# A change to a kernel

A Trainium2 kernel in raw Bass. Each change is traced through the code before it is run; then its result is given, and at the end why.

## The inputs

From the reference program:

~~~python
D_MODEL = 1024
BATCH = 1
SEQ = 1024
DEPTH = 1
GRID_W = 64
CTX_LEN = 256
HY_WIDTH = 512
HY_ORDER = 2
HY_COLS = (HY_ORDER + 1) * HY_WIDTH
S5_WIDTH = 512
S5_GROUP = 16
S5_GROUPS = S5_WIDTH // S5_GROUP
S5_STATE = 64
MIX_WIDTH = HY_WIDTH + S5_WIDTH
IN_COLS = HY_COLS + S5_WIDTH
SHORT_CONV = 3
POS_EMB_DIM = 33
FILTER_WIDTH = 64
FILTER_OUT = HY_ORDER * 2 * HY_WIDTH
DECAY_FAST = 0.3
DECAY_SLOW = 1.5
DECAY_TARGET = 1e-2
N_EXPERTS = 16
EXPERT_FF = 2816
CAPACITY_FACTOR = 2
N_MOD = 6
NORM_EPS = 1e-6
kernel_name = "hybrid_hyena_s5_ec_dit_block"
~~~

The reference program's inputs, by name, type and shape:

~~~text
x: float32 [1, 1024, 1024]
c: float32 [1, 1024]
ctx: float32 [1, 256, 1024]
c_ctx: float32 [1024]
mod_w: float32 [1, 1024, 6144]
mod_b: float32 [1, 6144]
norm1_g: float32 [1, 1024]
norm2_g: float32 [1, 1024]
w_in: float32 [1, 1024, 2048]
w_out: float32 [1, 1024, 1024]
conv_w: float32 [1, 3, 1536]
conv_b: float32 [1, 1536]
hy_w1: float32 [1, 33, 64]
hy_b1: float32 [1, 64]
hy_freq: float32 [1, 2, 64]
hy_w2: float32 [1, 64, 64]
hy_b2: float32 [1, 64]
hy_w3: float32 [1, 64, 2048]
hy_b3: float32 [1, 2048]
hy_bias: float32 [1, 2, 512]
s5_lam_re: float32 [1, 2, 32, 64]
s5_lam_im: float32 [1, 2, 32, 64]
s5_log_step: float32 [1, 2, 32]
s5_b_re: float32 [1, 2, 32, 64, 16]
s5_b_im: float32 [1, 2, 32, 64, 16]
s5_c_re: float32 [1, 2, 32, 16, 64]
s5_c_im: float32 [1, 2, 32, 16, 64]
s5_d: float32 [1, 512]
s5_glu_w: float32 [1, 512, 512]
s5_glu_b: float32 [1, 512]
router_w: float32 [1, 1024, 16]
ex_w_gate: float32 [1, 16, 1024, 2816]
ex_w_up: float32 [1, 16, 1024, 2816]
ex_w_down: float32 [1, 16, 2816, 1024]
final_g: float32 [1024]
~~~

## The kernel

This version passes the check below. Parts that the changes do not touch are left out, as marked.

~~~python
import math
from contextlib import ExitStack
import concourse.bass as bass
import numpy as np
from concourse import mybir
F32 = mybir.dt.float32
F32R = mybir.dt.float32r
I32 = mybir.dt.int32
U32 = mybir.dt.uint32
ALU = mybir.AluOpType
ACT = mybir.ActivationFunctionType
AX = mybir.AxisListType
P = 128
D = 1024
# ... lines 15 to 17 left out
KD = D // P
# ... lines 19 to 22 left out
NG, NP, NH = 32, 64, 16
# ... lines 24 to 29 left out
NE, FF, CAP = 16, 2816, 128
# ... lines 31 to 33 left out
TURN = 6.2831845
INV_TURN = 1.0 / (2.0 * math.pi)
NEXP = 2 * (T + 1)
LAGS = (2 * T - 1) * NH
# ... lines 38 to 43 stand in the diff
    tp = np.concatenate([np.arange(0, HALF, 2), np.arange(1, HALF, 2)]).astype(np.float64)
    out = {}
    def tiles(m):
        return m.reshape(4, P, -1).transpose(1, 0, 2)
# ... lines 48 to 52 left out
    quarter = [2 * np.pi * np.outer(4 * low + r, low + 0.5) / (2 * SEQ) for r in range(4)]
# ... lines 54 to 73 left out
class Links:
    def __init__(self, eng, sem):
        self.eng, self.sem, self.n = eng, sem, 0
    def __call__(self, ins):
        self.n += 1
        ins.then_inc(self.sem, 1)
        self.eng.wait_ge(self.sem, self.n)
def bcast(ap, shape):
    return ap.unsqueeze(len(shape) - 1).to_broadcast(shape)
class Core:
    def __init__(self, nc, ctx, ins, consts, out):
        self.nc, self.ctx, self.i, self.c, self.out = nc, ctx, ins, consts, out
        self.base = -(-nc.sbuf_base // 32) * 32
        self.arena = ctx.enter_context(nc.sbuf_tensor("arena", [P, 206 * 256], F32))
        self.ps = ctx.enter_context(nc.psum_tensor("psum", [P, 8, 512], F32))
        a = self.arena
        kb = 256
        def at(first, n, start=0):
            return a[:, int((start + first) * kb):int((start + first) * kb) + int(n * kb)]
        self.at = at
# ... lines 94 to 106 left out
        self.rstd = small[:, 384:400]
# ... lines 108 to 123 left out
        self.mod_d = dram("scratch_mod", 4, D)
        self.x1_d, self.x2_d = dram("scratch_x1", P, 8, HY), dram("scratch_x2", P, HQ, SEQ)
        self.z_u = nc.dram_tensor("scratch_u", (S5W, T, CH), F32).ap()
        self.z_y = nc.dram_tensor("scratch_y", (S5W, T, XCH), F32).ap()
# ... lines 128 to 133 stand in the diff
        self.stage_sems.append(self.nc.alloc_semaphore(name=name))
        return self.stage_sems[-1]
    def end_stage(self):
        if self.stage_sems:
# ... lines 138 to 140 left out
def prepare(k):
    nc, ps = k.nc, k.ps
    NC = 2 * PAIRS
    QA = 4
    NU, NSLOT = 24, 3
# ... lines 146 to 161 left out
    silu_c = k.at(136, 1).rearrange("p (k m) -> p k m", k=KD)
    sel = k.at(137, 1)[:, 0:P]
    acc = k.at(138, 2)
    bd = k.at(144, 2).rearrange("p (r c w h) -> p r c w h", r=2, c=2 * QA, w=2)
# ... lines 166 to 172 left out
    ep, et, ot = (k.at(166.5 + 8 * i, 8).rearrange("p (r d a n) -> p r d a n", r=2, d=2, a=QA) for i in range(3))
# ... lines 174 to 185 left out
    cneg = par[:, 512:1024].rearrange("p (c h) -> p c h", c=NC)
    wmod = k.i["mod_w"].rearrange("l (k p) n -> p (l k) n", p=P)
    loaded, ready, turned, silu, colsd, hload, hmm, hready, sine, sload, rload, spread, sturned, bturned, brawd, ctd, bbd = (
        k.sem("a_" + n) for n in ("rows", "const", "turned", "silu", "cols", "hload", "hmm", "hready", "sine", "sload", "rload", "spread",
# ... lines 190 to 197 stand in the diff
    dmm, cp, done = (k.sem("d_" + n) for n in ("mm", "cp", "done"))
# ... lines 199 to 205 stand in the diff
        e = slice(first[d], first[d] + T)
        shape = [P, QA, T, NH]
        pr, pi = bcast(pre[:, cols, e], shape), bcast(pim[:, cols, e], shape)
        cr, ci = (x[:, cols, :].unsqueeze(2).to_broadcast(shape) for x in (cre, cim))
# ... lines 210 to 219 left out
    with nc.Block() as block:
        @block.sync
        def _(sp):
# ... lines 223 to 225 left out
            def unit(u):
                c4, kk = divmod(u, 8)
                if u >= NSLOT:
                    sp.wait_ge(used, u - NSLOT + 1)
                sp.dma_start(wbuf[:, u % NSLOT], wmod[:, kk, c4 * 2 * D:(c4 + 1) * 2 * D]).then_inc(wgot[u % NSLOT], 16)
            def bias(c4):
                if c4 == 1:
                    sp.wait_ge(ready, 9)
                else:
                    sp.wait_ge(tr, 1)
# ... lines 236 to 238 left out
            def row_out(c4):
                sp.wait_ge(ev, c4 + 1)
# ... lines 241 to 247 left out
            def spec_out(i):
                order, g = divmod(i, 2)
                sp.wait_ge(done, 6 * i + 6)
                for s in (1, 0):
                    sp.dma_start(k.spec_d[order, 2 * s + g], spec[i][:, s].rearrange("p a c -> p (a c)")).then_inc(sput[s], 16)
# ... lines 253 to 271 left out
            for r, name in enumerate(("s5_b_re", "s5_b_im")):
                sp.dma_start(raw[32 * r:32 * r + 32, :], k.i[name][0].rearrange("d (a w) p h -> (d a) (w p h)", w=2)).then_inc(rload, 16)
            for r, name in enumerate(("s5_c_re", "s5_c_im")):
# ... lines 275 to 303 left out
            spec_out(1)
            for u in range(21, NU):
                unit(u)
            hyb(1)
# ... lines 308 to 317 stand in the diff
            nc.gpsimd.memset(k.ones, 1.0).then_inc(ready, 1)
            pool.wait_ge(ready, 1)
            nc.gpsimd.memset(hid2[FW:FW + 1, :], 1.0).then_inc(ready, 1)
            pool.wait_ge(ready, 2)
            nc.gpsimd.memset(bd, 0.0).then_inc(ready, 1)
# ... lines 323 to 330 left out
            def tables(q):
                if q:
                    pool.wait_ge(put_out, 16 * q)
                    pool.wait_ge(lmm, q)
                for d in range(2):
                    table(nc.gpsimd, link, ot, q, d, ct[:, 0], ct[:, 1], (1, T + 1), -1, pt[:, 0:512], pt[:, 512:1024])
                nc.gpsimd.memset(pt[:, 0:1], 0.0).then_inc(otd, 1)
                pool.wait_ge(otd, q + 1)
                pool.dma_start(k.s5_out[q], ot.rearrange("p r d a n -> p (r d a n)")).then_inc(put_out, 16)
# ... lines 340 to 342 left out
            pool.wait_ge(put_out, 64)
        @block.tensor
        def _(pe):
            def unit(u):
                c4, kk = divmod(u, 8)
                pe.wait_ge(wgot[u % NSLOT], 16 * (u // NSLOT + 1))
                if kk == 0 and c4:
                    pe.wait_ge(ev, c4)
                for g in range(4):
                    last = nc.tensor.matmul(ps[32 * g:32 * g + 32, 4, :], silu_c[:, kk, :], wbuf[:, u % NSLOT, g * 512:(g + 1) * 512], start=kk == 0, stop=kk == KD - 1)
                last.then_inc(used, 1)
# ... lines 354 to 391 left out
            def quarter(q):
                pe.wait_ge(afree, q // 2 + 1)
                pe.wait_ge(epd, q + 1)
                for i in range(4):
                    r, d = divmod(i, 2)
                    if i >= 2 or q:
                        pe.wait_ge(sev, 5 * q + max(i - 1, 0))
                    for a in range(QA):
                        last = nc.tensor.transpose(ps[:, 6 + i % 2, a * P:(a + 1) * P], ep[:, r, d, a, :], k.ident)
                    last.then_inc(str_, 1)
                pe.wait_ge(otd, q + 1)
                pe.wait_ge(bdd, q + 1)
                pe.wait_ge(sev, 5 * q + 3)
                o = [ps[32 * a:32 * a + 32, 6, 0:LAGS] for a in range(QA)]
                lhs = lambda r, d, a: bd[:, r, d * QA + a].rearrange("p w h -> p (w h)")
                for r in range(2):
                    for a in range(QA):
                        nc.tensor.matmul(o[a][:, 0:112], lhs(r, 1, a), ot[:, r, 1, a, NH:P], start=r == 0, stop=r == 1)
                for i, (r, d) in enumerate(((0, 0), (1, 0), (0, 1), (1, 1))):
# ... lines 411 to 416 left out
                last.then_inc(lmm, 1)
# ... lines 418 to 452 left out
            pe.wait_ge(ev, 1)
            for b in range(4):
                last = nc.tensor.transpose(ps[:, 3, b * P:(b + 1) * P], mod_rows[:, 0, b * P:(b + 1) * P], k.ident)
            last.then_inc(tr, 1)
# ... lines 457 to 474 left out
            pe.wait_ge(sev, 10)
# ... lines 476 to 495 left out
        def _(act):
            act.dma_start(w1, k.i["hy_w1"][0]).then_inc(hload, 16)
            act.dma_start(feats, k.c["feats_t"]).then_inc(hload, 16)
            for i, src in enumerate((k.i["hy_b1"], k.i["hy_b2"], k.i["hy_freq"][0, 0:1], k.i["hy_freq"][0, 1:2])):
                act.dma_start(vec[:, i:i + 1], src.rearrange("l n -> n l")).then_inc(hload, 16)
# ... lines 501 to 504 left out
            def sine_of(layer):
                act.wait_ge(hready, layer + 1)
                nc.scalar.activation(hid2[0:FW, :], hid1, ACT.Sin, scale=TURN).then_inc(sine, 1)
# ... lines 508 to 513 left out
            def total(order):
                act.wait_ge(summed, 8 * order + 8)
                nc.scalar.activation(acc, ps[:, 5, :], ACT.Copy).then_inc(accd, 1)
            def tokens(n):
                src = k.i["x"][0, (n - 2) * P:(n - 1) * P, :] if n >= 2 else k.i["ctx"][0, n * P:(n + 1) * P, :]
                if n >= 2:
                    act.wait_ge(ss, n - 1)
                act.dma_start(xin[:, n % 2, :], src).then_inc(xgot[n % 2], 16)
            def squares(*tiles):
                for n in tiles:
                    act.wait_ge(xgot[n % 2], 16 * (n // 2 + 1))
                    nc.scalar.activation(xin[:, n % 2, :], xin[:, n % 2, :], ACT.Square, accum_out=k.rstd[:, n:n + 1]).then_inc(ss, 1)
                for n in tiles:
                    if n + 2 < TOK // P:
                        tokens(n + 2)
            def half_of(i):
# ... lines 530 to 532 left out
                nc.scalar.activation(half[:, (i // 3) % 2, :], ps[:, 1, :], ACT.Copy).then_inc(cp, 1)
            def quarter(q):
                for i in range(4):
                    r, d = divmod(i, 2)
                    act.wait_ge(str_, 4 * q + i + 1)
                    if q and i == 0:
                        act.wait_ge(put_in, 16 * q)
                    nc.scalar.activation(et[:, r, d], ps[:, 6 + i % 2, :].rearrange("p (a n) -> p a n", a=QA), ACT.Copy).then_inc(sev, 1)
                act.wait_ge(sev, 5 * q + 4)
                act.dma_start(k.s5_in[q], et.rearrange("p r d a n -> p (r d a n)")).then_inc(put_in, 16)
                act.wait_ge(lmm, q + 1)
                if q:
                    act.wait_ge(put_lw, 16 * q)
                nc.scalar.activation(lw, ps[:, 6, 0:LAGS], ACT.Copy).then_inc(sev, 1)
                act.wait_ge(sev, 5 * q + 5)
                act.dma_start(k.s5_local[QA * q:QA * q + QA].rearrange("a w n -> (a w) n"), lw).then_inc(put_lw, 16)
# ... lines 549 to 551 left out
            nc.scalar.activation(k.at(178.5, 4), ps[:, 2:4, :].rearrange("p b n -> p (b n)"), ACT.Copy).then_inc(brawd, 1)
            act.wait_ge(aready, 1)
            nc.scalar.activation(dt, lt[:, 64:96], ACT.Exp).then_inc(adone, 1)
            for j in range(8):
                absolute(0, j)
                if j == 2:
                    act.wait_ge(aready, 2)
                    nc.scalar.activation(sc[0], sc[0], ACT.Exp).then_inc(adone, 1)
                if j == 4:
                    act.wait_ge(aready, 3)
                    nc.scalar.activation(sc[1], sc[1], ACT.Sin, scale=TURN)
                    nc.scalar.activation(sc[2], sc[2], ACT.Sin, scale=TURN).then_inc(adone, 1)
                if j == 6:
                    act.wait_ge(used, 8)
                    nc.scalar.activation(mod_rows[:, 0, :], ps[:, 4, :], ACT.Copy).then_inc(ev, 1)
# ... lines 567 to 575 left out
            tokens(0)
            tokens(1)
# ... lines 578 to 584 left out
            half_of(18)
            squares(6, 7)
            half_of(21)
            squares(8, 9)
# ... lines 589 to 596 stand in the diff
            def hidden(layer):
                dve.wait_ge(hmm, layer + 1)
                z = ps[0:FW, 6:8, :].rearrange("p b n -> p (b n)")
                link(ts(hid0, z, vec[:, layer:layer + 1], vec[:, 4 + layer:5 + layer], ALU.add, ALU.mult))
# ... lines 601 to 626 left out
            def mod_row(c4):
                dve.wait_ge(used, 8 * c4 + 8)
                dve.wait_ge(biasin[c4 % 2], 64)
                r = mod_rows[:, c4 % 2, :]
                tt(r, ps[:, 4, :], r, ALU.add).then_inc(ev, 1)
# ... lines 632 to 639 left out
            def odd(i):
# ... lines 641 to 643 left out
                if group in (1, 2) and s < 3:
                    dve.wait_ge(sput[s - 1], 16 * group)
# ... lines 646 to 658 left out
            def states_table(q, d):
                if q:
                    dve.wait_ge(str_, 4 * q)
                table(nc.vector, link, ep, q, d, bbar[:, 0], bbar[:, 1], (T + 2, 0), 1, t3, t4)
                if d:
                    nc.vector.tensor_copy(t3[:, 0:1], t4[:, 0:1]).then_inc(epd, 1)
            def diagonals(q):
                if q:
                    dve.wait_ge(lmm, q)
                else:
                    dve.wait_ge(ready, 3)
                for w in range(2):
                    p = slice(NP * w, NP * w + NP)
                    for r in range(2):
                        src = bbar[p, r].rearrange("p (d a) h -> p d a h", d=2)[:, :, QA * q:QA * q + QA, :]
                        dst = bd[p, r].rearrange("p (d a) w h -> p d a w h", d=2)[:, :, :, w, :]
                        last = nc.vector.tensor_copy(dst, src)
                last.then_inc(bdd, 1)
            def steps0():
                dve.wait_ge(adone, 1)
# ... lines 679 to 681 left out
                tt(sc[0], bcast(xr, [P, NC, NEXP]), e, ALU.mult).then_inc(aready, 1)
                link(tt(sc[1], bcast(tau, [P, NC, NEXP]), e, ALU.mult))
                link(ts(sc[2], sc[1], 0.25, None, ALU.add))
            def steps1():
# ... lines 686 to 688 left out
                ts(w0, tau, float(T), None, ALU.mult).then_inc(aready, 1)
                dve.wait_ge(aready, 3)
# ... lines 691 to 693 left out
            def steps2():
                dve.wait_ge(adone, 3)
# ... lines 696 to 724 left out
            def modulation_columns():
                dve.wait_ge(tr, 1)
# ... lines 727 to 745 left out
            nc.vector.tensor_copy(q0, lt[:, 64:96]).then_inc(aready, 1)
# ... lines 747 to 805 left out
            r = k.rstd[:, 0:TOK // P]
            ts(r, r, 1.0 / D, EPS, ALU.mult, ALU.add).then_inc(mean, 1)
            dve.wait_ge(root, 1)
            nc.vector.reciprocal(r, r)
def mix(k):
    nc, ps = k.nc, k.ps
# ... lines 812 to 818 stand in the diff
    ends = {i: n for n, i in enumerate(last_unit)}
    ready = {2: 2, 0: 6, 1: NT}
    turns = {i: [i - 15] for i in range(15, 23)}
    turns.update({31: [8], 32: [9], 33: [10], 34: [11, 12], 35: [13, 14, 15]})
    state_at = {8 + 3 * q if q else 10: q for q in range(NQ)}
    turn_unit = {m: i for i in turns for m in turns[i]}
# ... lines 825 to 836 stand in the diff
    ubuf = [k.at(160 + 5 * s, 5) for s in range(3)]
    ubuf_of = [0, 1, 2, 1]
    x1_out = k.at(176, 8).rearrange("p (s j c) -> p s j c", s=2, j=8)
    array = lambda first: k.at(first, 2.5).rearrange("p (c j) -> p c j", j=CH)
    cs = [(array(first), array(first + 2.5)) for first in (0, 5, 10, 170)]
    t3, t4 = array(15), array(17.5)
    t12 = [(array(first), array(first + 2.5)) for first in (20, 122)]
    bu = [(array(first), array(first + 2.5)) for first in (160, 25)]
    turn_t, dec = array(30), array(32.5)
    uc = [k.at(first, 2.5).rearrange("p (g j) -> p g j", j=CH) for first in (156, 192, 165)]
    et = k.at(152, 4).rearrange("p (r d a n) -> p r d a n", r=2, d=2, a=A)
# ... lines 848 to 855 stand in the diff
    mm, mid, conv, own, whi, wlo, vtr, vev, pre = (k.sem("p_" + n) for n in ("mm", "mid", "conv", "own", "whi", "wlo", "vtr", "vev", "pre"))
    tgot, ogot = k.sem("q_in"), k.sem("q_out")
    ugot = [k.sem(f"q_u{b}") for b in range(3)]
    yput = [k.sem(f"q_put{b}") for b in range(2)]
    smm, sev, angs, angc, sins, omm, oev, scand, std = (k.sem("q_" + n) for n in ("smm", "sev", "angs", "angc", "sins", "omm", "oev", "scan", "std"))
    w_in = k.i["w_in"].rearrange("l (k p) n -> p (l k) n", p=P)
# ... lines 862 to 866 left out
    with nc.Block() as block:
        @block.sync
        def _(sp):
            def tokens(n):
# ... lines 871 to 877 stand in the diff
                c = chunks[n]
                sp.dma_start(wraw[n % NW], w_in[:, :, c * P:(c + 1) * P]).then_inc(wgot[n % NW], 16)
            src = k.z_u.rearrange("(g h) s j -> s h g j", h=NH)
            lsrc = k.s5_local.rearrange("a (w h) n -> w h a n", w=2)
# ... lines 882 to 886 left out
            def in_tables(q):
                if q:
                    sp.wait_ge(smm, C * q)
                else:
                    sp.wait_ge(hlo, NT)
                t = k.s5_in[q // 2].rearrange("p (r a n) -> p r a n", r=4, a=4)[:, :, A * (q % 2):A * (q % 2) + A, :]
                sp.dma_start(et.rearrange("p r d a n -> p (r d) (a n)"), t.rearrange("p r a n -> p r (a n)")).then_inc(tgot, 16)
            def out_tables(q):
# ... lines 895 to 899 left out
                sp.dma_start(ot.rearrange("p r d a n -> p (r d) (a n)"), t.rearrange("p r a n -> p r (a n)")).then_inc(ogot, 16)
# ... lines 901 to 903 left out
            def chunk_inputs(q):
                if q >= 3:
                    sp.wait_ge(omm, q - 2)
                for s in range(T):
                    sp.dma_start(uc[q % 3][NH * s:NH * s + NH, :, :], src[s, :, G * q:G * q + G, :]).then_inc(ugot[q % 3], 16)
            def put_outputs(q):
# ... lines 910 to 925 stand in the diff
                    weights(ends[i] + NW)
                if i in ends and ends[i] < 4:
                    put_inputs(ends[i])
                if i == 8:
                    sp.wait_ge(uout[0], 16)
# ... lines 931 to 936 stand in the diff
                    sp.wait_ge(uout[2], 16)
                    chunk_inputs(2)
                if i in state_at and state_at[i] + 1 < NQ:
                    in_tables(state_at[i] + 1)
# ... lines 941 to 963 left out
        def _(pe):
            def turn_tokens(n):
                pe.wait_ge(norm, n + 1)
                if n >= 2:
                    pe.wait_ge(ev, n - 1)
                for kk in range(KD):
                    last = nc.tensor.transpose(ps[:, 4 + 2 * (n % 2) + kk // 4, (kk % 4) * P:(kk % 4 + 1) * P], xn[:, n % 2, kk * P:(kk + 1) * P], k.ident)
                last.then_inc(tr, 1)
            def product(i):
# ... lines 973 to 979 left out
                high, low = (c_high, c_low) if s == 2 else (x_high, x_low)
                for kk in range(KD):
                    nc.tensor.matmul(o, whigh[n % NW][:, kk], high[:, kk, t], start=kk == 0, stop=False)
                    nc.tensor.matmul(o, whigh[n % NW][:, kk], low[:, kk, t], start=False, stop=False)
                    last = nc.tensor.matmul(o, wlow[n % NW][:, kk], high[:, kk, t], start=False, stop=kk == KD - 1)
                last.then_inc(mm, 1)
            def turn_channels(m):
# ... lines 987 to 989 left out
                pe.wait_ge(sev, C * NQ if m >= 11 else C * states_done[turn_unit[m]] - 1)
                for j in range(4):
                    src = z_t[:, n % NZ, :].rearrange("p (q e r) -> p r e q", e=2, r=2)[:, r, j // 2, (j % 2) * P:(j % 2 + 1) * P]
                    last = nc.tensor.transpose(ps[:, turn_bank(m), j * P:(j + 1) * P], src, k.ident)
                last.then_inc(vtr, 1)
            def states(q):
                pe.wait_ge(tgot, 16 * (q + 1))
                pe.wait_ge(ugot[q % 3], 16 * T * (q // 3 + 1))
                if q == 0:
                    pe.wait_ge(ev, NT)
                if turns_done[q]:
                    pe.wait_ge(vev, turns_done[q])
                for c in range(C):
                    d, a = divmod(c, A)
                    n = q * C + c
                    if n >= 2:
                        pe.wait_ge(sev, n - 1)
# ... lines 1007 to 1017 left out
            def outputs(q):
# ... lines 1019 to 1022 left out
                for a in range(A):
# ... lines 1024 to 1026 left out
                    for r, st in enumerate(t12[q % 2]):
                        for w in range(2):
                            p = slice(NP * w, NP * w + NP)
                            nc.tensor.matmul(o[w], ot[p, r, 0, a, :], st[p, a, CCH - 1:CH - 1], start=False, stop=False)
                        for w in range(2):
                            p = slice(NP * w, NP * w + NP)
                            last = nc.tensor.matmul(o[w], ot[p, r, 1, a, :], st[p, A + a, CH - 2:CCH - 2:-1], start=False, stop=r == 1)
# ... lines 1034 to 1052 left out
                for m in turns.get(i, []):
                    turn_channels(m)
        @block.scalar
        def _(act):
            def scaled(n):
# ... lines 1058 to 1064 stand in the diff
                nc.scalar.activation(high[:, :, columns_of(n)], h[n % 3], ACT.Copy).then_inc(hhi, 1)
            def high_part(n):
                act.wait_ge(wgot[n % NW], 16 * (n // NW + 1))
                if n >= NW:
                    act.wait_ge(mm, last_unit[n - NW] + 1)
                nc.scalar.activation(whigh[n % NW], wraw[n % NW], ACT.Copy).then_inc(whi, 1)
            def middle(i):
                n, s = units[i]
                c = chunks[n]
                act.wait_ge(mm, i + 1)
                if i == 12:
                    act.wait_ge(tr, NT)
# ... lines 1077 to 1083 left out
                nc.scalar.activation(z_t[:, n % NZ, 512 * s:512 * s + 512], ps[:, i % 4, :], ACT.Identity, bias=k.cols[:, rb + c:rb + c + 1], scale=k.cols[:, r0 + 12 + c:r0 + 13 + c]).then_inc(mid, 1)
            def keep(m):
# ... lines 1086 to 1090 left out
                nc.scalar.activation(k.v[:, 4 * r:4 * r + 4, q * P:(q + 1) * P], ps[:, turn_bank(m), :].rearrange("p (j c) -> p j c", j=4), ACT.Copy).then_inc(vev, 1)
            def sines(q):
                cos, sin = cs[q % 4]
                act.wait_ge(angs, q + 1)
                nc.scalar.activation(sin, sin, ACT.Sin, scale=TURN).then_inc(sins, 1)
                act.wait_ge(angc, q + 1)
                nc.scalar.activation(cos, cos, ACT.Sin, scale=TURN).then_inc(sins, 1)
            def states(q):
# ... lines 1099 to 1103 left out
                for c in range(C):
                    act.wait_ge(smm, q * C + c + 1)
                    nc.scalar.activation(bre[:, c, :], ps[:, 4 + c % 2, 0:CH], ACT.Copy)
                    nc.scalar.activation(bim[:, c, :], ps[:, 4 + c % 2, CH:2 * CH], ACT.Copy).then_inc(sev, 1)
            def outputs(q):
                if q >= 2:
                    act.wait_ge(yput[q % 2], 16 * T * (q // 2))
                act.wait_ge(omm, q + 1)
                nc.scalar.activation(ys[q % 2].rearrange("p (a w) j -> p w a j", w=2), ps[:, 6:8, 0:A * P].rearrange("p w (a j) -> p w a j", a=A), ACT.Copy).then_inc(oev, 1)
# ... lines 1113 to 1120 stand in the diff
            scaled(5)
            high_tile(3)
            high_part(2)
            scaled(6)
# ... lines 1125 to 1130 left out
            for n in range(7, NT):
                high_tile(n)
            sines(0)
            for i in range(7, len(units)):
                if i >= 12:
                    middle(i)
                if i - 1 in ends and ends[i - 1] + NW < NCT:
                    high_part(ends[i - 1] + NW)
# ... lines 1139 to 1152 left out
        def _(pool):
            for n in range(NT):
                high, low = (c_high, c_low) if n < 2 else (x_high, x_low)
                t = columns_of(n)
                pool.wait_ge(hhi, n + 1)
                nc.gpsimd.tensor_tensor(low[:, :, t], h[n % 3], high[:, :, t].bitcast(F32), ALU.subtract).then_inc(hlo, 1)
        flat = lambda x: x.rearrange("p c j -> p (c j)")
        @block.vector
        def _(dve):
            link = Links(dve, own)
            tt, ts = nc.vector.tensor_tensor, nc.vector.tensor_scalar
            def evacuate(n):
                dve.wait_ge(tr, n + 1)
# ... lines 1166 to 1169 left out
                for kk in range(KD):
                    last = ts(h[n % 3][:, kk], ps[:, 4 + 2 * (n % 2) + kk // 4, (kk % 4) * P:(kk % 4 + 1) * P],
                              k.scale1[:, w, kk:kk + 1], k.mod_cols[:, kk, w:w + 1], ALU.mult, ALU.add)
                last.then_inc(ev, 1)
            def low_part(n):
                dve.wait_ge(whi, n + 1)
                tt(wlow[n % NW], wraw[n % NW], whigh[n % NW].bitcast(F32), ALU.subtract).then_inc(wlo, 1)
            def neighbours(i):
                n, s = units[i]
                c = chunks[n]
# ... lines 1180 to 1201 left out
            def unit(i):
# ... lines 1203 to 1206 left out
                if i - 1 in ends and ends[i - 1] + NW < NCT:
                    low_part(ends[i - 1] + NW)
# ... lines 1209 to 1230 left out
            def turn_in(q):
# ... lines 1232 to 1234 left out
                dve.wait_ge(sev, C * (q + 1))
# ... lines 1236 to 1303 left out
def long_convs(k):
# ... lines 1305 to 1312 left out
    ring = [k.sem(f"l_ring{s}") for s in range(4)]
    sgot = [k.sem(f"l_spec{f}") for f in range(4)]
    mm, cp, read, own, done, inv, fin = (k.sem("l_" + n) for n in ("mm", "cp", "read", "own", "done", "inv", "fin"))
    xgot, rgot, ygot, wgot, ggot, pre, gel, whi, wlo, xhi, xlo = (k.sem("l_" + n) for n in ("x", "rows", "y", "w", "gw", "pre", "gelu", "whi", "wlo", "xhi", "xlo"))
    def bank(order, f):
        return 4 * ((f + order) % 2)
    with nc.Block() as block:
        @block.sync
        def _(sp):
# ... lines 1322 to 1356 left out
            sp.dma_start(k.wo, k.i["w_out"].rearrange("l (q p) n -> p (l q) n", p=P)).then_inc(wgot, 16)
# ... lines 1358 to 1361 left out
        def _(pe):
# ... lines 1363 to 1368 left out
            def backward(order, n, kks):
# ... lines 1370 to 1372 left out
                first = order
# ... lines 1374 to 1420 left out
        def _(act):
            for order in range(2):
                for f in range(4):
# ... lines 1424 to 1429 left out
                    nc.scalar.activation(half[:, f % 2, 1, :], ps[:, b + 3, :], ACT.Copy).then_inc(cp, 1)
# ... lines 1431 to 1433 left out
            act.wait_ge(wgot, 16)
            act.wait_ge(inv, 12)
            for kk in (3, 0, 1):
                nc.scalar.activation(k.w_high[kk], k.wo[:, kk, :], ACT.Copy).then_inc(whi, 1)
            for q in range(4):
                act.wait_ge(fin, 13 + q)
                nc.scalar.activation(k.x_high[q], k.x2t[:, q, :], ACT.Copy).then_inc(xhi, 1)
# ... lines 1441 to 1529 left out
def output_and_route(k):
# ... lines 1531 to 1550 left out
    yhi, ylo, whi, wlo = (k.sem("g_" + n) for n in ("yhi", "ylo", "whi", "wlo"))
    mm, sig, fin, got, omm, own, xg = (k.sem("g_" + n) for n in ("mm", "sig", "fin", "got", "omm", "own", "x"))
    rgot, ss, mean, rt, hh, tr, tev, lmm, ex, exd, atr, ftr, spilled, sel_in = (
        k.sem("r_" + n) for n in ("load", "ss", "mean", "sqrt", "h2", "tr", "tev", "lmm", "ex", "exp", "atr", "ftr", "spilled", "sel"))
    put = [k.sem(f"r_put{s}") for s in range(2)]
    with nc.Block() as block:
        @block.sync
        def _(sp):
# ... lines 1559 to 1563 left out
            for m in range(8):
                sp.wait_ge(got, 2 * m + 2)
# ... lines 1566 to 1572 left out
            sp.wait_ge(tr, 8)
# ... lines 1574 to 1577 left out
        def _(act):
            nc.scalar.activation(w_high[2], wo[:, 2, :], ACT.Copy).then_inc(whi, 1)
# ... lines 1580 to 1586 left out
            for q in range(4):
                act.wait_ge(fin, 2 * q + 2)
                nc.scalar.activation(y_high[q], y5[:, q, :], ACT.Copy).then_inc(yhi, 1)
                nc.scalar.activation(w_high[4 + q], wo[:, 4 + q, :], ACT.Copy).then_inc(whi, 1)
            def squares(n):
                m, h = divmod(n, 2)
                act.wait_ge(got, n + 1)
# ... lines 1594 to 1598 left out
            def root(m):
                act.wait_ge(mean, m + 1)
                nc.scalar.activation(k.rstd[:, m:m + 1], k.rstd[:, m:m + 1], ACT.Sqrt).then_inc(rt, 1)
            def turned(m):
                act.wait_ge(tr, m + 1)
                if m:
                    act.wait_ge(lmm, m)
                nc.scalar.activation(h2t, ps[:, 0:2, :].rearrange("p b n -> p (b n)"), ACT.Copy).then_inc(tev, 1)
# ... lines 1607 to 1621 left out
        def _(pe):
# ... lines 1623 to 1632 left out
            def turn(m):
# ... lines 1634 to 1640 left out
                last.then_inc(tr, 1)
            def logits(m):
# ... lines 1643 to 1645 left out
                last.then_inc(lmm, 1)
# ... lines 1647 to 1659 left out
            for n in range(16):
                if n >= 4:
                    pe.wait_ge(got, n - 3)
                products(n, range(4 if n < 4 else 0, KD)).then_inc(omm, 1)
# ... lines 1664 to 1679 left out
        def _(dve):
# ... lines 1681 to 1691 left out
            def residual(n):
# ... lines 1693 to 1695 left out
                if n >= 4:
                    dve.wait_ge(got, n - 3)
# ... lines 1698 to 1700 left out
                nc.vector.tensor_tensor(x2[:, m, h * 512:(h + 1) * 512], x2[:, m, h * 512:(h + 1) * 512], t, ALU.add).then_inc(got, 1)
# ... lines 1702 to 1706 left out
            def normed(m):
# ... lines 1708 to 1710 left out
                if m >= 2:
                    dve.wait_ge(put[m % 2], 16 * (m // 2))
                    dve.wait_ge(tr, m - 1)
# ... lines 1714 to 1723 left out
            dve.wait_ge(lmm, 8)
# ... lines 1725 to 1748 left out
            first = upper[:, 3]
# ... lines 1750 to 1755 left out
class Weights:
    chunks = [(0, 1024), (1024, 1024), (2048, FF - 2048)]
    NCW = len(chunks)
    FT = FF // P
    KH = KD // 2
    NS, NHI = 6, 3
    DOWN = 4 * NCW
    tiles = [min(4, FF // P - 4 * d) for d in range(-(-FF // 512))]
    UNITS = DOWN + len(tiles)
    def __init__(self, k):
        assert self.UNITS % self.NS == 0 and self.UNITS % self.NHI == 0
        self.raw = [k.over(f"w_raw{s}", 16 * s, 16, F32) for s in range(self.NS)]
        self.got = [k.ctx.enter_context(k.nc.semaphore(f"e_got{s}")) for s in range(self.NS)]
# ... lines 1769 to 1772 left out
    def load(self, eng, e, n):
        s, w = n % self.NS, self.elements(n)
        if n < self.DOWN:
            f0, cols = self.chunks[n // 4]
            k0 = self.KH * (n % 2)
            src = self.gate_up[n % 4 // 2][0, bass.ds(e, 1), :, k0:k0 + self.KH, f0:f0 + cols].rearrange("e p k f -> p (e k) f")
            dst = self.raw[s][:, 0:w].rearrange("p (k f) -> p k f", k=self.KH)
        else:
            d = n - self.DOWN
            src = self.down[d][0, bass.ds(e, 1)].rearrange("e p f n -> p (e f) n")
            dst = self.raw[s][:, 0:w].rearrange("p (f n) -> p f n", f=self.tiles[d])
        eng.dma_start(dst, src).then_inc(self.got[s], 16)
def experts(k):
    nc, ps = k.nc, k.ps
    wt = k.weights
    chunks, KH, NCW, FT, NS, NHI, UNITS, DOWN, tiles = wt.chunks, wt.KH, wt.NCW, wt.FT, wt.NS, wt.NHI, wt.UNITS, wt.DOWN, wt.tiles
    raw, got, elements = wt.raw, wt.got, wt.elements
    XT_AT = DOWN + 3
    low = [k.over(f"w_low{s}", 16 * s, 16) for s in range(NS)]
    high = [k.over(f"w_high{s}", 16 * (NS + s), 16) for s in range(NHI)]
# ... lines 1793 to 1803 left out
    used, hi_done, lo_done, idxr, gat, xtr, xev, silu, amul, atr, ahi, alo, yev, put, spared = (
        k.sem("e_" + n) for n in ("used", "high", "low", "idx", "gather", "xtr", "xev", "silu", "amul", "atr", "ahi", "alo", "yev", "put", "spared"))
    xhi = k.sem("e_xhi")
# ... lines 1807 to 1814 left out
    with nc.Block() as block:
        @block.sync
        def _(sp):
            def loads(e, first):
                for n in range(first, UNITS):
                    sp.wait_ge(used, multiplied(e, n - NS))
# ... lines 1821 to 1825 left out
        def _(pool):
# ... lines 1827 to 1832 left out
            def tokens(e, last):
                if not last:
                    nc.gpsimd.tensor_tensor(idx_next.bitcast(I32), k.idx_t[:, bass.ds(e + 1, 1)], zero, ALU.add).then_inc(idxr, 1)
                    pool.wait_ge(idxr, 2 * e + 2)
                    pool.wait_ge(xtr, e + 1)
                    pool.wait_ge(spared, 2 * e + 2)
                    nc.gpsimd.tensor_tensor(spare, spare, spare, ALU.add).then_inc(spared, 1)
                    pool.indirect_dma_start(xe, None, k.h2, bass.IndirectOffsetOnAxis(ap=idx_next, axis=0)).then_inc(gat, 16)
                    pool.wait_ge(gat, e * 16 + 32)
                pool.wait_ge(yev, e + 2)
                if not last:
                    pool.wait_ge(spared, 2 * e + 3)
                    nc.gpsimd.tensor_tensor(spare, spare, spare, ALU.add).then_inc(spared, 1)
                pool.indirect_dma_start(k.moe, bass.IndirectOffsetOnAxis(ap=k.idx_now, axis=0), ye, None, compute_op=ALU.add).then_inc(put, 16)
                pool.wait_ge(put, e * 16 + 16)
                if not last:
                    nc.gpsimd.tensor_tensor(k.idx_now.bitcast(I32), idx_next.bitcast(I32), zero, ALU.add).then_inc(idxr, 1)
                    pool.wait_ge(idxr, 2 * e + 3)
            experts_of(pool, tokens)
        @block.tensor
        def _(pe):
# ... lines 1854 to 1868 left out
            def products(e, last_e):
                pe.wait_ge(xev, e + 1)
                for n in range(UNITS):
# ... lines 1872 to 1899 left out
                    last.then_inc(used, 1)
# ... lines 1901 to 1905 left out
            pe.sem_inc(used, NS)
# ... lines 1907 to 1909 left out
        def _(act):
            def high_part(e, n):
                act.wait_ge(got[n % NS], e * (16 * UNITS // NS) + 16 * (n // NS + 1))
                act.wait_ge(used, multiplied(e, n - NHI))
                w = elements(n)
                nc.scalar.activation(high[n % NHI][:, 0:w], raw[n % NS][:, 0:w], ACT.Copy).then_inc(hi_done, 1)
            def high_tokens(e):
                act.wait_ge(xtr, e + 1)
                nc.scalar.activation(xt_h, ps[:, 4:6, :].rearrange("p b n -> p (b n)"), ACT.Copy).then_inc(xhi, 1)
            def step(e, last_e):
                for n in range(UNITS):
# ... lines 1921 to 1924 left out
                    if n % 4 == 2 and n < DOWN:
                        c, w = n // 4, chunks[n // 4][1]
                        act.wait_ge(used, multiplied(e, n - 1))
# ... lines 1928 to 1930 left out
                    if n % 4 == 1 and 5 <= n <= DOWN + 1:
                        c = n // 4 - 1
                        act.wait_ge(atr, e * NCW + c + 1)
                        nc.scalar.activation(at_h[:, at_cols(c)], two(4, chunks[c][1]), ACT.Copy).then_inc(ahi, 1)
# ... lines 1935 to 1941 left out
        def _(dve):
            def low_part(e, n):
                dve.wait_ge(hi_done, e * UNITS + n + 1)
                w = elements(n)
                nc.vector.tensor_tensor(low[n % NS][:, 0:w], raw[n % NS][:, 0:w], high[n % NHI][:, 0:w].bitcast(F32), ALU.subtract).then_inc(lo_done, 1)
# ... lines 1947 to 1975 left out
def finish(k):
# ... lines 1977 to 1981 left out
    outd, got = k.sem("z_out"), [k.sem(f"z_load{m}") for m in range(8)]
# ... lines 1983 to 2021 left out
        k.weights = Weights(k)
# ... lines 2023 to 2048 left out
~~~

## The check

Each version is built for the chip and then run in the instruction-level simulator with its race detector on. The run must end, and the outputs must be finite and agree with the reference within bounds. A version can fail by a data race, a semaphore race, a deadlock, NaN or inf, wrong values, a read of memory that it has not written, or a refusal by the build. The simulator fills memory that was never written with NaN and refuses most reads of bytes that still belong to an earlier tile.

## Change 1, to the kernel above

~~~diff
--- before.py
+++ after.py
@@ -38,6 +38,7 @@
 ROWS = {"c": (0, 8), "c_ctx": (8, 8), "norm1": (16, 8), "conv": (24, 36), "conv_b": (60, 12),
         "d": (72, 4), "glu_b": (76, 4), "mod_b": (80, 16)}
 NROWS = 96
+FIRST_CHUNK = 12
 def shape_constants():
     low = np.arange(HALF // 2, dtype=np.float64)
     f = np.concatenate([low, HALF - 1 - low])
@@ -128,6 +129,13 @@
         self.h2 = nc.dram_tensor("scratch_h2", (SEQ, D), F32).ap()
         self.moe = nc.dram_tensor("scratch_moe", (SEQ, D), F32).ap()
         self.stage_sems = []
+        kept = lambda name: ctx.enter_context(nc.semaphore(name))
+        self.spec_put = [kept(f"k_spec{s}") for s in range(2)]
+        self.tables_in, self.local_put = kept("k_tables_in"), kept("k_local")
+        self.tokens_got = [kept(f"k_x{s}") for s in range(5)]
+        self.first_weights = kept("k_w0")
+        self.token_slots = [at(first, 4) for first in (112, 116, 120, 124, 192)]
+        self.w_in_first = self.over("p_wraw0", 128, 4, F32).rearrange("p (k n) -> p k n", k=KD)
     def over(self, name, first, n, dtype=F32R):
         return self.nc.alloc_sbuf_tensor_at(name, [P, n * 256], dtype, offset=self.base + first * 1024)[:, :]
     def sem(self, name):
@@ -190,8 +198,9 @@
                                   "sturned", "bturned", "braw", "ct", "bbar"))
     used, ev, tr, rowput, kload, kmm, kf, absd, summed, asum, accd, amm, afree, sdr, own, pown, hybin = (
         k.sem("a_" + n) for n in ("used", "ev", "tr", "rowput", "kload", "kmm", "kf", "abs", "summed", "asum", "acc", "amm", "afree", "sd", "own", "pown", "hyb"))
-    aready, adone, cn, otd, epd, bdd, str_, lmm, sev, put_in, put_out, put_lw = (
-        k.sem("s_" + n) for n in ("aready", "adone", "cneg", "ot", "ep", "bd", "tr", "lmm", "ev", "put_in", "put_out", "put_lw"))
+    aready, adone, cn, otd, epd, bdd, str_, lmm, sev, put_out = (
+        k.sem("s_" + n) for n in ("aready", "adone", "cneg", "ot", "ep", "bd", "tr", "lmm", "ev", "put_out"))
+    put_in, put_lw, sput = k.tables_in, k.local_put, k.spec_put
     xin = k.at(100, 8).rearrange("p (s n) -> p s n", s=2)
     xgot = [k.sem(f"a_x{i}") for i in range(2)]
     ss, mean, root = (k.sem("a_" + n) for n in ("ss", "mean", "root"))
@@ -199,7 +208,6 @@
     wgot = [k.sem(f"a_w{s}") for s in range(NSLOT)]
     biasin = [k.sem(f"a_bias{s}") for s in range(2)]
     dgot = [k.sem(f"d_got{s}") for s in range(2)]
-    sput = [k.sem(f"d_put{s}") for s in range(2)]
     row_banks = (6, 0)
     def table(eng, link, out, q, d, cre, cim, first, sign, s0, s1):
         cols = slice(d * PAIRS + QA * q, d * PAIRS + QA * q + QA)
@@ -308,10 +316,14 @@
             row_out(2)
             dft(6)
             dft(7)
+            sp.wait_ge(used, NU)
+            for n, xin_slot in enumerate(k.token_slots):
+                src = k.i["x"][0, (n - 2) * P:(n - 1) * P, :] if n >= 2 else k.i["ctx"][0, n * P:(n + 1) * P, :]
+                sp.dma_start(xin_slot, src).then_inc(k.tokens_got[n], 16)
+            c = FIRST_CHUNK
+            sp.dma_start(k.w_in_first, k.i["w_in"].rearrange("l (k p) n -> p (l k) n", p=P)[:, :, c * P:(c + 1) * P]).then_inc(k.first_weights, 16)
             spec_out(2)
             spec_out(3)
-            for s in range(2):
-                sp.wait_ge(sput[s], 64)
             sp.wait_ge(rowput, 128)
         @block.gpsimd
         def _(pool):
@@ -589,8 +601,6 @@
             act.wait_ge(mean, 1)
             nc.scalar.activation(k.rstd[:, 0:TOK // P], k.rstd[:, 0:TOK // P], ACT.Sqrt).then_inc(root, 1)
             quarter(3)
-            act.wait_ge(put_in, 64)
-            act.wait_ge(put_lw, 64)
         @block.vector
         def _(dve):
             link = Links(dve, own)
@@ -812,7 +822,7 @@
     NT, NX, NW, NZ = TOK // P, 5, 3, 3
     NQ, A = 8, 2
     C, G = 2 * A, 2 * A
-    chunks = [12, 13, 14, 15, 4, 5, 6, 7, 8, 9, 10, 11, 0, 1, 2, 3]
+    chunks = [FIRST_CHUNK, 13, 14, 15, 4, 5, 6, 7, 8, 9, 10, 11, 0, 1, 2, 3]
     NCT = len(chunks)
     units = [(n, s) for s in (2, 0, 1) for n in range(3)] + [(3, s) for s in (2, 0, 1)] + [(n, s) for n in range(4, NCT) for s in range(2)]
     last_unit = [max(i for i, (x, _) in enumerate(units) if x == n) for n in range(NCT)]
@@ -825,12 +835,12 @@
     states_done = {i: sum(s <= i for s in state_at) for i in range(len(units))}
     turns_done = {q: sum(turn_unit[m] < i for m in turn_unit) for i, q in state_at.items()}
     output_at = {13 + 3 * q: q for q in range(NQ)}
-    xin = k.at(176, 4 * NX).rearrange("p (s n) -> p s n", s=NX)
+    xin = k.token_slots
     xn = k.at(36, 8).rearrange("p (s n) -> p s n", s=2)
     h = [k.over(f"p_h{i}", at, 4, F32).rearrange("p (k t) -> p k t", k=KD) for i, at in enumerate((152, 156, 25))]
     x_high, x_low = (k.over(f"p_x{n}", 48 + 32 * i, 32).rearrange("p (k t) -> p k t", k=KD) for i, n in enumerate(("high", "low")))
-    c_high, c_low = (k.over(f"p_c{n}", 112 + 8 * i, 8).rearrange("p (k t) -> p k t", k=KD) for i, n in enumerate(("high", "low")))
-    wraw = [k.over(f"p_wraw{s}", 128 + 4 * s, 4, F32).rearrange("p (k n) -> p k n", k=KD) for s in range(NW)]
+    c_high, c_low = (k.over(f"p_c{n}", 176 + 8 * i, 8).rearrange("p (k t) -> p k t", k=KD) for i, n in enumerate(("high", "low")))
+    wraw = [k.w_in_first] + [k.over(f"p_wraw{s}", 128 + 4 * s, 4, F32).rearrange("p (k n) -> p k n", k=KD) for s in range(1, NW)]
     wlow = [k.over(f"p_wlow{s}", 128 + 4 * s, 4).rearrange("p (k n) -> p k n", k=KD) for s in range(NW)]
     whigh = [k.over(f"p_whigh{s}", 140 + 4 * s, 4).rearrange("p (k n) -> p k n", k=KD) for s in range(NW)]
     z_t = k.at(36, 4 * NZ).rearrange("p (s t) -> p s t", s=NZ)
@@ -848,8 +858,8 @@
     ot = k.at(112, 4).rearrange("p (r d a n) -> p r d a n", r=2, d=2, a=A)
     ll = k.at(120, 2).rearrange("p (a w n) -> p a w n", a=A, w=2)
     ys = [k.at(116 + 2 * b, 2).rearrange("p (g j) -> p g j", j=XCH) for b in range(2)]
-    got = [k.sem(f"p_x{s}") for s in range(NX)]
-    wgot = [k.sem(f"p_w{s}") for s in range(NW)]
+    got = k.tokens_got
+    wgot = [k.first_weights] + [k.sem(f"p_w{s}") for s in range(1, NW)]
     uout = [k.sem(f"p_uout{s}") for s in range(3)]
     x1o, x2o = ([k.sem(f"p_{n}out{q}") for q in range(HQ)] for n in ("x1", "x2"))
     norm, tr, ev, hhi, hlo = (k.sem("p_" + n) for n in ("norm", "tr", "ev", "hhi", "hlo"))
@@ -871,7 +881,7 @@
                 if n >= NX:
                     sp.wait_ge(norm, n - NX + 1)
                 src = k.i["x"][0, (n - 2) * P:(n - 1) * P, :] if n >= 2 else k.i["ctx"][0, n * P:(n + 1) * P, :]
-                sp.dma_start(xin[:, n % NX, :], src).then_inc(got[n % NX], 16)
+                sp.dma_start(xin[n % NX], src).then_inc(got[n % NX], 16)
             def weights(n):
                 if n >= NW:
                     sp.wait_ge(mm, last_unit[n - NW] + 1)
@@ -910,16 +920,11 @@
                 sp.wait_ge(oev, q + 1)
                 for t in range(T):
                     sp.dma_start(dst[t, :, G * q:G * q + G, :], ys[q % 2][NH * t:NH * t + NH, :, :]).then_inc(yput[q % 2], 16)
-            tokens(0)
-            tokens(1)
-            weights(0)
-            tokens(2)
-            tokens(3)
             weights(1)
-            tokens(4)
             weights(2)
-            for n in range(5, NT):
+            for n in range(NX, NT):
                 tokens(n)
+            sp.wait_ge(k.tables_in, 64)
             in_tables(0)
             for i in range(6, len(units)):
                 if i in ends and ends[i] + NW < NCT:
@@ -931,6 +936,7 @@
                     chunk_inputs(0)
                     chunk_inputs(1)
                 if i == 9:
+                    sp.wait_ge(k.local_put, 64)
                     out_tables(0)
                 if i == 11:
                     sp.wait_ge(uout[1], 32)
@@ -1058,7 +1064,7 @@
                 act.wait_ge(got[n % NX], 16 * (n // NX + 1))
                 if n >= 2:
                     act.wait_ge(tr, n - 1)
-                nc.scalar.activation(xn[:, n % 2, :], xin[:, n % NX, :], ACT.Copy, scale=k.rstd[:, n:n + 1]).then_inc(norm, 1)
+                nc.scalar.activation(xn[:, n % 2, :], xin[n % NX], ACT.Copy, scale=k.rstd[:, n:n + 1]).then_inc(norm, 1)
             def high_tile(n):
                 act.wait_ge(ev, n + 1)
                 high = c_high if n < 2 else x_high
@@ -1113,8 +1119,12 @@
             for n in range(4):
                 scaled(n)
             high_part(0)
+            act.wait_ge(k.tables_in, 64)
+            act.wait_ge(k.local_put, 64)
             high_tile(0)
             high_tile(1)
+            for s in range(2):
+                act.wait_ge(k.spec_put[s], 64)
             scaled(4)
             high_part(1)
             high_tile(2)
~~~

### Trace

1. Hunks in order.
- a. Adds `FIRST_CHUNK = 12`.
- b. `Core` gains semaphores that outlive a stage: `spec_put[0..1]`, `tables_in`, `local_put`, `tokens_got[0..4]`, `first_weights`. It also gains `token_slots` at KiB 112, 116, 120, 124, 192 and `w_in_first` at 128..132.
- c, d. In `prepare`, `put_in`, `put_lw` and `sput` become the kept semaphores.
- e. SP in `prepare`, after `wait_ge(used, NU)`, loads five token tiles and the first `w_in` chunk. The final `sput` waits go.
- f. ACT in `prepare` loses its final `put_in` and `put_lw` waits.
- g, h. In `mix`, `chunks[0]` is renamed, `xin` becomes the slots, `c_high`/`c_low` move from 112..128 to 176..192, and `wraw[0]` is `w_in_first`.
- i, j. `got` and `wgot[0]` become kept semaphores; `tokens` indexes a list.
- k, l. SP drops `tokens(0..4)` and `weights(0)`; it gains waits on `tables_in` and `local_put`.
- m, n. `scaled` indexes a list; ACT gains waits on `tables_in`, `local_put`, `spec_put`.

2. Counts. TOK/P is 10, matching `squares(8, 9)`. The prefetch brings each `tokens_got[n]` to 16. `scaled(0)` waits for 16·(0//5+1) = 16. `tokens(5)` waits for `norm` ≥ 1 and raises slot 0 to 32, which `scaled(5)` waits for. `tokens(9)` raises slot 4 to 32. `high_part(0)` waits for `first_weights` ≥ 16; `weights(3)` raises it to 32 after `mm`. `put_in` and `put_lw` each receive four increments of 16, giving 64. Each `sput[s]` gets 16 from each of four `spec_out` calls, giving 64. Every new wait is reachable, so no deadlock follows from these counts.

3. Do the prefetch writes overwrite live data in `prepare`? The destinations are 112..132 and 192..196. Printed neighbours are `xin` 100..108, `silu_c` at 136, `ep` 166.5..174.5, `et` 174.5..182.5 and `ot` 182.5..190.5. None overlaps. `used` ≥ 24 means all modulation matmuls have finished reading `wbuf`. Three slots of 2·D floats are 24 KiB; the gap 112..136 below `silu_c` is also 24 KiB, but the `wbuf` line is left out. The occupant of 192..196 is left out too. Nothing printed conflicts.

4. Moved `c_high`/`c_low`. `high_tile(0)` writes 176..184, overlapping `et` (source of the `s5_in` DMA) and `ot`. ACT now waits `tables_in` ≥ 64 first, and the Trainium skill, DMA: Bandwidth & Descriptors, says the full count means all data landed. `ot` is covered by the unchanged `pool.wait_ge(put_out, 64)`. Pool writes `c_low` after `hhi`, behind the same ACT waits. Later, `x1_out` at 176..184 reuses the bytes of `c_high`, last read by PE in unit 9, `(3, 2)`. The `x1_out` writer is left out; anything behind `mm` of a later unit follows unit 9. As far as the printed addresses go, `c_low` shares bytes with no printed `mix` buffer: `cs[3]` ends at 175 and `uc[1]` starts at 192.

5. Slot 4 against `uc[1]` at 192..194.5. `chunk_inputs(1)` is issued at i = 8, after `in_tables(0)`, which waits `hlo` ≥ 10. That needs `high_tile(9)`, `evacuate(9)`, `turn_tokens(9)` and `norm` ≥ 10, which is `scaled(9)`, the last reader of slot 4. The chain closes it.

6. Slots 0 to 2 against `ot` at 112, `ys` at 116 and `ll` at 120. `out_tables(0)` at i = 9 stands after the same `hlo` wait on SP. `ys` is written after `omm`, which depends on tables SP loads after that wait. Both follow `scaled(9)`.

7. Removed `put_lw` wait. `s5_local` is read in `out_tables`, behind SP's new `local_put` wait at i = 9. The address of `lw` is left out. Writes in `mix` that precede ACT's `local_put` wait are `xn` (36..44), `whigh[0]` (140..144), DVE's `h[0]`, `h[1]`, `h[2]` (152, 156, 25), `wlow[0]` (128), and `weights(1)`, `weights(2)` (132..140). Whether `lw` lies under one cannot be read.

8. Removed `sput` waits. `spec_out(2)` and `spec_out(3)` may still be reading `spec[i]` as `mix` begins. Its addresses are left out. The new ACT wait stands after `high_tile(1)` and before `high_tile(2)`, the first write into `x_high` (48..80); Pool's first `x_low` write (80..112) follows `hhi` ≥ 3. Sources inside 48..112 are therefore protected; sources under `xn`, `h` or the weight slots would be exposed. `z_t` (36..48) is written after `mm`, and `middle` runs only from unit 12 on, after the wait in ACT's order. The DRAM side, `spec_d`, is read in `long_convs`, after the end of `mix`, which ACT reaches only past this wait.

9. Do moved waits create a semaphore race? `tables_in` is waited in steps during `prepare`: `put_in` ≥ 16·q precedes the copies of quarter q, whose DMA follows, so one DMA is in flight at a time. The new waits ask for 64, the total, which only all increments meet. `sput[s]` at `spec_out(2)` and `(3)` has two in flight as before, with a final wait for the total. The kept semaphores are not in `stage_sems`, so `end_stage` does not clear them under a flying DMA. `tokens(5)` increments slot 0 only after `norm` ≥ 1, which follows the wait for 16.

10. SP's first `mix` instructions are now `weights(1)` and `weights(2)`, writing 132..140 without a wait. Before the change they also had none for n < NW, and `silu_c`, `sel`, `acc` are engine operands finished at the block end. `et` in `mix` (152..156) is loaded behind `hlo` and `tables_in`.

11. Aliasing and build. `w_in_first` is one tensor object, written by the prefetch and read by `high_part(0)` under that name. The token slots are arena views, written before read. `self.over` is a method and `self.base` is set earlier in `__init__`. The DMAs are F32 to F32 on SP, so no cast arises. Eleven kept semaphores are added and ten stage ones removed, small against the 256 on the core, of which some are reserved. Whether the builder accepts a block that ends with DMAs in flight, the Trainium skill does not say; it is not counted.

12. Weighing. No printed line shows a fault. The remaining exposure is a data race through unseen addresses: `spec`, `lw`, and whatever holds 128..132 and 192..196 in `prepare`, with a semaphore race a distant second. The riskiest visible access is `high_tile(0)` writing `c_high` over `et` while its DMA may be in flight, closed by `act.wait_ge(k.tables_in, 64)`. The forecast is a pass.

Verdict before the run: it passes the check (chance of passing: 66 in 100).

### Result

The version passed the check. It also gave the right result on a Trainium2 chip.

## Why change 1 passed

A near version read memory that it had not written, or went out of bounds:

~~~text
RuntimeError: Attempt to read data for sbuf tensor p_wraw0_1671 (id: 44) accessed memory that's potentially conflicting with
  - arena (line 88, 
~~~

From that version to this one:

~~~diff
--- before.py
+++ after.py
@@ -136,5 +136,5 @@
         self.first_weights = kept("k_w0")
         self.token_slots = [at(first, 4) for first in (112, 116, 120, 124, 192)]
-        self.w_in_first = at(128, 4).rearrange("p (k n) -> p k n", k=KD)
+        self.w_in_first = self.over("p_wraw0", 128, 4, F32).rearrange("p (k n) -> p k n", k=KD)
     def over(self, name, first, n, dtype=F32R):
         return self.nc.alloc_sbuf_tensor_at(name, [P, n * 256], dtype, offset=self.base + first * 1024)[:, :]
@@ -841,5 +841,5 @@
     x_high, x_low = (k.over(f"p_x{n}", 48 + 32 * i, 32).rearrange("p (k t) -> p k t", k=KD) for i, n in enumerate(("high", "low")))
     c_high, c_low = (k.over(f"p_c{n}", 176 + 8 * i, 8).rearrange("p (k t) -> p k t", k=KD) for i, n in enumerate(("high", "low")))
-    wraw = [k.over(f"p_wraw{s}", 128 + 4 * s, 4, F32).rearrange("p (k n) -> p k n", k=KD) for s in range(NW)]
+    wraw = [k.w_in_first] + [k.over(f"p_wraw{s}", 128 + 4 * s, 4, F32).rearrange("p (k n) -> p k n", k=KD) for s in range(1, NW)]
     wlow = [k.over(f"p_wlow{s}", 128 + 4 * s, 4).rearrange("p (k n) -> p k n", k=KD) for s in range(NW)]
     whigh = [k.over(f"p_whigh{s}", 140 + 4 * s, 4).rearrange("p (k n) -> p k n", k=KD) for s in range(NW)]
~~~

The place most easily broken is the prefetch of the first `w_in` chunk, written in `prepare` and read in `mix`. The simulator refuses most reads of bytes that still belong to an earlier tile, so here writer and reader must use one tensor. Here `self.w_in_first = self.over("p_wraw0", 128, 4, F32)` is built once, SP's DMA writes it, and `wraw = [k.w_in_first] + [...]` hands the same object to `high_part(0)` and `low_part(0)`.

The near version wrote through `at(128, 4)`, a view of `arena`, while `mix` allocated a fresh `p_wraw0` over the same KiB 128..132. With `weights(0)` dropped, nothing wrote `p_wraw0` under that name before its first read. The message names `p_wraw0_1671` and `arena`; the reader is not named and is likely `high_part(0)`, behind `first_weights` ≥ 16. The rule comes from the message and the check's description, not from a skill page. Addresses and waits are the same in both versions, so the fault is likely the checker's alone; the near version on a chip is not run.

The token slots need no such care: both sides use `arena` views. `high_tile(0)` overwriting `et` is held by `act.wait_ge(k.tables_in, 64)`.

The trace in hindsight. Step 11 decided it: `w_in_first` is one object, written and read under one name; step 4 closed `c_high` over `et`. Step 4's "`c_low` shares bytes with no printed `mix` buffer" stands only for printed addresses: `k.v`, which ACT's `keep` writes in `mix`, has its address left out. Step 11 is false in "Eleven kept semaphores are added": two `spec_put`, `tables_in`, `local_put`, five `tokens_got` and `first_weights` make ten, as many as the stage ones removed. Step 7's list of writes is short: `tokens(5)` to `tokens(8)` wait only for `norm` ≥ 1 to 4, so they can also write slots 0 to 3 (112..128) before ACT's `local_put` wait. Neither slip changes the verdict. Steps 3, 7 and 8 rested on left-out addresses (`wbuf`, `lw`, `spec`), and step 2 on unprinted `spec_out(0)`. The pass settles these for the simulator, and shows that the build accepts blocks ending with DMAs in flight.

To carry over. When a load is hoisted into an earlier stage of a kernel that overlays named tensors on an arena, check that the hoisted DMA and the first reader use the same tensor object, not merely the same bytes.
